# A change to a kernel

A Trainium2 kernel in raw Bass. Each change is traced through the code before it is run; then its result is given, and at the end why.

## The inputs

From the reference program:

~~~python
D_MODEL = 1024
BATCH = 1
SEQ = 1024
DEPTH = 1
DEC_BATCH = 8
DEC_SEQ = 4
PAST_LEN = 4096
PAGE_SIZE = 128
HEAD_DIM = 64
ATT_HEADS = 8
ATT_KV_HEADS = 2
ATT_REP = ATT_HEADS // ATT_KV_HEADS
CMP_BLOCK = 32
CMP_STRIDE = 16
CMP_HIDDEN = 64
SEL_BLOCK = 64
SEL_TOPN = 16
WINDOW = 512
SEL_Q_BLOCK = 64
WIN_Q_BLOCK = 128
N_BUCKETS = 32
MAX_DISTANCE = 128
SSD_HEADS = 8
SSD_HEAD_DIM = 64
SSD_GROUPS = 2
SSD_REP = SSD_HEADS // SSD_GROUPS
SSD_STATE = 64
SSD_CONV = 4
SSD_CHUNK = 128
D_ATT = ATT_HEADS * HEAD_DIM
D_SSD = SSD_HEADS * SSD_HEAD_DIM
D_MIX = D_ATT + D_SSD
D_KV = ATT_KV_HEADS * HEAD_DIM
D_CONV = D_SSD + 2 * SSD_GROUPS * SSD_STATE
D_FF = ((8 * D_MODEL // 3 + 255) // 256) * 256
OFF_KV = D_ATT
OFF_GATE = OFF_KV + 6 * D_KV
OFF_Z = OFF_GATE + 3 * ATT_HEADS
OFF_XBC = OFF_Z + D_SSD
OFF_DT = OFF_XBC + D_CONV
D_IN = OFF_DT + SSD_HEADS
RMS_EPS = 1e-6
SEL_FORCE = 1e30
kernel_name = 'hymba_nsa_ssd_step'
~~~

The reference program's inputs, by name, type and shape:

~~~text
x_prompt: float32 [1, 1024, 1024]
x_sample: float32 [8, 4, 1024]
cache_k_cmp: float32 [1, 320, 128, 2, 64]
cache_v_cmp: float32 [1, 320, 128, 2, 64]
cache_k_sel: float32 [1, 320, 128, 2, 64]
cache_v_sel: float32 [1, 320, 128, 2, 64]
cache_k_win: float32 [1, 8, 512, 2, 64]
cache_v_win: float32 [1, 8, 512, 2, 64]
state_conv: float32 [1, 8, 3, 768]
state_ssm: float32 [1, 8, 8, 64, 64]
page_table: int32 [8, 32]
norm_mix: float32 [1, 1024]
w_in: float32 [1, 1024, 2592]
q_norm: float32 [1, 64]
k_norm: float32 [1, 64]
cmp_pe: float32 [1, 2, 32, 64]
cmp_w1: float32 [1, 2, 32, 64, 64]
cmp_w2: float32 [1, 2, 64, 64]
rel_bias: float32 [32, 8]
conv_w: float32 [1, 4, 768]
conv_b: float32 [1, 768]
dt_bias: float32 [1, 8]
a_log: float32 [1, 8]
d_skip: float32 [1, 8]
ssd_norm: float32 [1, 512]
w_out: float32 [1, 1024, 1024]
norm_ffn: float32 [1, 1024]
w_gate: float32 [1, 1024, 2816]
w_up: float32 [1, 1024, 2816]
w_down: float32 [1, 2816, 1024]
~~~

## The kernel

This version passes the check below. Parts that the changes do not touch are left out, as marked.

~~~python
import math
from collections import deque, namedtuple
from contextlib import ExitStack, contextmanager
import numpy as np
import concourse.bass as bass
from concourse import mybir
from concourse.alu_op_type import AluOpType as ALU
ACT = mybir.ActivationFunctionType
AX = mybir.AxisListType
F32 = mybir.dt.float32
U32 = mybir.dt.uint32
I32 = mybir.dt.int32
P = 128
DM, SEQ, DB, DS, PAST, PAGE = 1024, 1024, 8, 4, 4096, 128
HD, NH, NG, REP = 64, 8, 2, 4
CSTRIDE, CHID, SELB, TOPN, WIN = 16, 64, 64, 15, 512
NBUCK, MAXDIST = 32, 128
DKV = NG * HD
DATT, DSSD, DCONV = NH * HD, 512, 768
# ... lines 20 to 27 left out
NT = SEQ // P
NS = DB * DS
KT = DM // P
TOK = SEQ + NS
PER = 4
B4 = 4
BIASW = 384
F32R = mybir.dt.float32r
HI, LO = 0, 1
# ... lines 37 to 60 left out
    at, out = 0, []
# ... lines 62 to 65 left out
    return np.concatenate(out, axis=1)
# ... lines 67 to 90 left out
def stage(nc, names):
    with ExitStack() as ctx:
        found = {}
        nums = []
        for name in names.split():
            count = 1
            if "*" in name:
                name, count = name.split("*")
            sems = [ctx.enter_context(nc.semaphore(f"{name}_{i}")) for i in range(int(count))]
            nums += [x.num for x in sems]
            found[name] = sems[0] if count == 1 else sems
        yield named(**found)
        with nc.Block() as block:
            @block.sync
            def _(sp):
                nums.sort()
                first = 0
                for i in range(1, len(nums) + 1):
                    if i == len(nums) or nums[i] != nums[i - 1] + 1:
                        sp.sem_clear(range(nums[first], nums[i - 1] + 1))
                        first = i
class Chain:
    def __init__(self, engine, sem):
        self.engine, self.sem, self.n = engine, sem, 0
    def __call__(self, instruction):
        self.n += 1
        instruction.then_inc(self.sem, 1)
        self.engine.wait_ge(self.sem, self.n)
        return instruction
Q_RAW, Q_UNITS = 2, 4
# ... lines 121 to 124 left out
W_RING, X_RING, EV_RING, RAW_RING = 3, 3, 3, 3
# ... lines 126 to 142 left out
        at = (g * REP + 2 * rp) * BCOPIES * BIASW + 127 - p0
        sp.dma_start(m.table[p0:p0 + BCOPIES, k % 2, :, SEQ - 256:SEQ],
                     bass.AP(m.negbias_dram.tensor, at, [[BIASW - 1, BCOPIES], [BCOPIES * BIASW, 2], [1, 256]])).then_inc(sem, 16)
def stage_project(nc, io, m):
    c = m.c
    n = NT + 1
    rows = [P] * NT + [NS]
    blocks = column_blocks()
    kind = [x[0] for x in blocks]
# ... lines 152 to 174 left out
    raw = a("w_in_raw", [P, RAW_RING, 4, P])
# ... lines 176 to 192 left out
    z_ = Region(nc, m.z_start, m.z_end)
    m.relx = z_("relx", [NBUCK + 1, NH])
    m.onehot = z_("onehot", [NBUCK + 1, BIASW])
    m.biasrow = z_("biasrow", [NH, BIASW])
    m.biasneg = z_("biasrow_negated", [NH, BIASW])
# ... lines 198 to 203 stand in the diff
    N_CMP = SEQ // CSTRIDE
    pe_rows = z_("cmp_pe_rows", [2 * CSTRIDE, 2, P])
    pe_T = z_("cmp_pe_T", [P, 2, 2 * CSTRIDE])
    w2 = z_("cmp_w2_early", [CHID, 2, HD])
    up = z_("second_half", [CHID, 2, NG, N_CMP + 2])
    hid = z_("hidden", [CHID, 2, NG, N_CMP])
# ... lines 210 to 241 left out
    with stage(nc, "x_loaded*3 raw_landed*3 first_landed*3 w_first w_hi w_ready x_root x_scaled x_turned u_whole u_hi u_ready projected taken_a "
# ... lines 243 to 266 left out
        def load_parameters(sp):
            for dst, src, sem in (
                    (m.alog[:, :], bass.AP(io.a_log.tensor, 0, [[0, P], [1, 8]]), m.params_in),
                    (m.gffn[:, :], io.norm_ffn.rearrange("o (c p) -> p (o c)", p=P), m.params_in),
# ... lines 271 to 280 stand in the diff
                def load_x(j):
# ... lines 282 to 601 left out
                def roots(i):
                    x_ = norms.index(i)
                    act.wait_ge(s.summed, x_ + 1)
                    if x_ >= 2:
                        taken(act, norms[x_ - 2])
                    nc.scalar.activation(rs[:, x_ % 2, :], SUMS[:, 0:PIECE], ACT.Sqrt, scale=1.0 / HD, bias=c("eps")).then_inc(s.rooted, 1)
# ... lines 608 to 724 left out
            def _(dve):
# ... lines 726 to 909 left out
                nc.vector.tensor_copy(raws[:, :, :, 0:3], SIDE[:, 0:6 * 24].rearrange("p (c b t) -> p c b t", c=6, b=DB)
# ... lines 911 to 917 stand in the diff
                    if i == last_item[6] + 1:
                        for h, (lo, hi) in enumerate(((0, 4), (4, 6))):
# ... lines 920 to 949 left out
    sb = Region(nc, m.work_end, m.mix_start)
# ... lines 951 to 953 left out
def by_head_pair(ap):
# ... lines 955 to 961 stand in the diff
    xe = sb("x_to_end", [P, 2, DSSD])
    xes = sb("x_to_end_s", [NS, DSSD])
# ... lines 964 to 966 left out
# ... lines 967 to 973 stand in the diff
# ... lines 974 to 978 left out
# ... lines 979 to 985 stand in the diff
    rows = [NS] + [P] * NT
    cols = [slice(SEQ, TOK)] + [slice(j * P, (j + 1) * P) for j in range(NT)]
    tile = [NT] + list(range(NT))
# ... lines 989 to 995 left out
# ... lines 996 to 1006 stand in the diff
            def _(pe):
# ... lines 1008 to 1094 left out
                def turn_out(b):
# ... lines 1096 to 1099 left out
                    if b >= 1:
                        pe.wait_ge(s.out_taken, b)
                    for i in range(2):
                        src = s0[:, b, i * P:(i + 1) * P] if b < DB else states[:, NT, i * P:(i + 1) * P]
# ... lines 1104 to 1110 stand in the diff
                        front(i)
# ... lines 1112 to 1118 left out
            def _(act):
                chain = Chain(act, s.act_c)
                def exps(i):
# ... lines 1122 to 1124 left out
                    for h in range(2):
                        act.wait_ge(s.seg_ready, 2 * i + h + 1)
                        nc.scalar.activation(seg[0:r, i % 2, 4 * h:4 * h + 4, 0:r],
                                             m.bank[SEG0 + h][0:r, 0:4 * r].rearrange("p (h l) -> p h l", h=4),
                                             ACT.Exp).then_inc(s.e_ready, 1)
                def square(i):
                    act.wait_ge(s.gated, i + 1)
                    for g in range(NG):
# ... lines 1133 to 1142 stand in the diff
                                         ACT.Copy).then_inc(s.out_taken, 1)
                act.wait_ge(s.sums_taken, 1)
                nc.scalar.activation(ex[:, :, :, :], sums[:, :, :, :], ACT.Exp)
# ... lines 1146 to 1148 left out
                for i in range(n + 1):
                    if i < n:
                        exps(i)
                    if i >= 3:
# ... lines 1153 to 1163 stand in the diff
                def steps(i):
# ... lines 1165 to 1189 left out
                for i in range(n + 1):
                    if i < n:
                        to_end(i)
                    if i + 2 < n:
# ... lines 1194 to 1199 stand in the diff
                def prologue():
                    nc.vector.tensor_tensor(strict_s[:, :], c("s_ones")[0:NS, 0:NS], tri(0), ALU.subtract)
# ... lines 1202 to 1266 left out
                def back(i):
                    r, j = rows[i], i - 1
                    if i >= 1:
# ... lines 1270 to 1282 left out
                        x.then_inc(s.sb_added, 1)
                    dve.wait_ge(s.yo_ready, i + 1)
                    nc.vector.tensor_tensor(by_head(out(i)), by_head(m.bank[YO][0:r, :]), per_head(decay(i, AC), r),
                                            ALU.mult).then_inc(s.yo_taken, 1)
# ... lines 1287 to 1297 stand in the diff
                        front(i)
                    if i == 0:
# ... lines 1300 to 1312 stand in the diff
                    for j in range(2):
                        src = io.cmp_w1[0, kv, 16 * j:16 * (j + 1), :, :].rearrange("(q s) d h -> (s d) q h", s=2)
                        sp.dma_start(w.w1[:, kv, :, j, :], src).then_inc(s.cmp_loaded, 16)
                for b in range(0, DB, 2):
# ... lines 1317 to 1327 stand in the diff
def stage_prompt_attention(nc, io, m):
    c = m.c
    assert SEQ // SELB <= 16
    sb = Region(nc, m.prompt_att_start, m.work_end)
# ... lines 1332 to 1337 left out
    U = NT * NG * 2
    negmax = sb("neg_max", [P, U, 2, 3])
    sums = sb("row_sums", [P, U, 2, 3])
    scale = sb("row_scale", [P, U, 2, 3])
    qd, units = m.qd, UNITS
    CMP, SEL, WINB = 0, 1, 2
# ... lines 1344 to 1386 left out
    with stage(nc, "gates_out gates_in tables q_loaded*2 q_split zeroed table_in*2 scored prepared exp_done rated scaled turned copied_v copied_a weighted o_taken dve_c pool_c") as s:
        def copied(engine, F):
            engine.wait_ge(s.copied_a if by_act[F] else s.copied_v, copies_before[F])
        with nc.Block() as block:
            @block.sync
            def _(sp):
# ... lines 1393 to 1405 left out
                for u in range(Q_RAW, U):
# ... lines 1407 to 1415 left out
                    if u == 14:
# ... lines 1417 to 1423 stand in the diff
                sp.wait_ge(s.gates_in, 16 * DB * NG)
# ... lines 1425 to 1497 left out
            def _(act):
                def exps(u, i):
                    t, g, rp = units[u]
                    n, branch, r = 4 * u + i, i // 2, i % 2
                    act.wait_ge(s.prepared, n + 1)
                    br, ring = (SEL, psel) if branch == 0 else (WINB, pwc)
                    p = ring[:, u % RING_P, r, 0:keys_of(t, branch)]
                    x = nc.scalar.activation(p, p, ACT.Exp, scale=-1.0, bias=negmax[:, u, r, br:br + 1],
                                             accum_out=sums[:, u, r, br:br + 1])
                    if branch == 1:
                        p = pwc[:, u % RING_P, r, CC:CC + cmp_keys(t)]
                        x = nc.scalar.activation(p, p, ACT.Exp, scale=-1.0, bias=negmax[:, u, r, CMP:CMP + 1],
                                                 accum_out=sums[:, u, r, CMP:CMP + 1])
                    x.then_inc(s.exp_done, 1)
                for u in range(U + BEHIND):
                    for i in range(4):
                        if u >= BEHIND:
                            for f in share(u - BEHIND, i):
                                if by_act[first_fill[u - BEHIND] + f]:
                                    copy(act, u - BEHIND, f)
                        if u < U:
                            exps(u, i)
# ... lines 1520 to 1553 left out
            def _(dve):
# ... lines 1555 to 1612 left out
                        ended = ends_at[u, i]
# ... lines 1614 to 1620 stand in the diff
    comp = lambda u, qs=range(8): [("comp", u, q) for q in qs]
    keys = lambda hb, js=range(8): [("keys", hb, j, b) for j in js for b in range(B4)]
# ... lines 1623 to 1632 left out
def sample_chunks():
    comp = lambda us: [("comp", u, sh, h) for u in us for sh in range(2) for h in range(2)]
# ... lines 1635 to 1665 stand in the diff
    at = {fill: f for f, fill in enumerate(order)}
# ... lines 1667 to 1675 stand in the diff
            return order[f][3] % 2 == 1 or (order[f][2] >= 4 and order[f][3] == 2)
        if kind == "comp":
            return order[f][2] % 2 == 1 or order[f][2] == 4
# ... lines 1679 to 1685 stand in the diff
        def copied(engine, f):
            engine.wait_ge(s.copied_a if ACT_FILLS[f] else s.copied_v, copies_before[f])
        def used(engine, *fill):
# ... lines 1689 to 1697 stand in the diff
                vs = io.s_v_sel.rearrange("o b t g d -> t (o b) (g d)")
# ... lines 1699 to 1705 left out
                def store(hb):
                    sp.wait_ge(s.o_ready, hb + 1)
                    for b in range(B4):
                        t0 = (hb * B4 + b) * DS
                        dst = io.o_dram[t0:t0 + DS, :].rearrange("t (g r d) -> t g r d", g=NG, r=REP)
# ... lines 1711 to 1716 stand in the diff
                                     ).then_inc(s.w2_in, 16)
                sp.dma_start(w.wk[:, :, :], window(io.cache_k_win, 0)).then_inc(s.win_k_in, 16)
                load_values(0)
                sp.wait_ge(s.turned, at["win", 0, 3] + 1)
                sp.dma_start(w.wk[:, :, :], window(io.cache_k_win, 1)).then_inc(s.win_k_in, 16)
                used(sp, "weights", 0, 9)
                load_values(1)
# ... lines 1724 to 1732 stand in the diff
                            pool.wait_ge(s.grouped, 4 * hb + 2 * h + sh + 1)
                        elif kind == "keys":
# ... lines 1735 to 1751 stand in the diff
# ... lines 1752 to 1756 left out
                    if kind == "comp":
                        u, q = hb, i
                        G = 2 * u + q // 4
# ... lines 1760 to 1786 left out
                def compress(f, u, q):
                    copied(pe, f)
                    if q == 0:
# ... lines 1790 to 1793 left out
                        elif u >= 2:
                            pe.wait_ge(s.added, 2 * u - 2)
                    mm = nc.tensor.matmul(m.bank[u % 2][:, :], m.cmp.w1[:, u % 2, q, :, :].rearrange("p j h -> p (j h)"),
                                          w.fill[:, f % SLOTS, :], start=(q == 0), stop=(q == 7))
# ... lines 1798 to 1803 stand in the diff
# ... lines 1804 to 1807 left out
                    mm.then_inc(s.projected, 1)
# ... lines 1809 to 1814 stand in the diff
                        mm = nc.tensor.matmul(m.bank[6][32 * b:32 * b + 32, 0:255], w.q[:, hb, b, :],
                                              w.kcT[:, b * 256:b * 256 + 255], start=True, stop=True)
                    mm.then_inc(s.used, 2)
# ... lines 1818 to 1914 left out
            def _(act):
# ... lines 1916 to 1922 left out
                def hidden(u):
                    act.wait_ge(s.added, 2 * u + 2)
                    if u >= 1:
# ... lines 1926 to 1931 stand in the diff
                        act.wait_ge(s.c_scored, hb)
                    nc.scalar.activation(w.kcT[:, :], w.kraw[:, hb, :], ACT.Square).then_inc(s.squared, 1)
# ... lines 1934 to 1937 left out
                def compressed_exp(hb):
# ... lines 1939 to 1941 left out
                    nc.scalar.activation(w.pc[:, 0:255], m.bank[6][:, 0:255], ACT.Exp, bias=w.nm[:, hb, 0:1],
# ... lines 1943 to 1948 stand in the diff
                                         ACT.Copy).then_inc(s.raw_taken, 1)
# ... lines 1950 to 1953 left out
                def scores_exp(hb, e):
                    act.wait_ge(s.s_ready, hb + 1)
# ... lines 1956 to 1964 stand in the diff
# ... lines 1965 to 1981 left out
            def _(dve):
                chain = Chain(dve, s.dve_c)
                def group(G, h):
                    u, sh = divmod(G, 2)
                    chunk = ("comp", u, sh, h)
                    chunk_here(dve, chunk)
                    if G >= 2:
                        dve.wait_ge(s.turned, at["comp", (G - 2) // 2, 4 * (G % 2) + 3] + 1)
# ... lines 1990 to 1995 stand in the diff
                                            ALU.add).then_inc(s.added, 1)
                    nc.vector.tensor_tensor(w.up[CHID:P, 0:255], w.up[CHID:P, 0:255], m.bank[u % 2][CHID:P, 257:512],
                                            ALU.add).then_inc(s.added, 1)
# ... lines 1999 to 2025 left out
                def compressed_weights(hb):
# ... lines 2027 to 2029 left out
# ... lines 2030 to 2035 stand in the diff
# ... lines 2036 to 2052 left out
                def first_max():
# ... lines 2054 to 2059 stand in the diff
                    i = nc.vector.tensor_tensor(
# ... lines 2061 to 2102 left out
                for f in range(n_fills + 2):
# ... lines 2104 to 2107 left out
                    if f + 3 in first_of and first_of[f + 3] >= 2:
# ... lines 2109 to 2114 stand in the diff
                        since = f - END[hb]
# ... lines 2116 to 2141 left out
                            row_scales(hb)
# ... lines 2143 to 2153 stand in the diff
    w.vn = sb("new_v", [DS, B4, 2, DKV])
# ... lines 2155 to 2161 stand in the diff
    w.pc = sb("p_cmp_s", [P, 256])
    w.imp = sb("importance", [P, 257])
    w.score = sb("score", [P, SCORES])
    w.left = sb("not_selected", [P, SCORES])
    w.top = sb("top", [P, 16])
    w.mask = sb("block_mask", [P, 64])
# ... lines 2168 to 2183 stand in the diff
    place_token_sums(nc, m, m.base_end, m.base_end + 14 * size, m.base_end + 17 * size, m.mix_start)
# ... lines 2185 to 2188 left out
    raw = nc.alloc_sbuf_tensor_at("w_out_raw", [P, KT, DM], F32, offset=m.base_end)
    wo = low("w_out", [P, 2, KT, DM], F32R)
# ... lines 2191 to 2196 left out
    rows = [P] * NT + [NS]
    four = lambda bank, r: bank[:, :].rearrange("p (k q) -> p k q", k=4)[:, :, 0:r]
    mixed_T = lambda j, h: four(m.bank[6 + h] if j == NT or h == 1 else m.mix[:, j, 0:DATT], rows[j])
    with stage(nc, "o_loaded x_loaded*3 w_loaded*8 w_hi w_split turned mT_hi mT_ready mixed h_ready h_stored h_normed "
                   "h_turned u_whole u_sum u_hi u_split h_root h_rstd act_c h_early") as s:
        with nc.Block() as block:
# ... lines 2203 to 2228 left out
            def _(act):
# ... lines 2230 to 2238 left out
                def statistics(j):
# ... lines 2240 to 2242 left out
                    nc.scalar.activation(ss[0:r, 2 + j % 2:3 + j % 2], ss[0:r, 0:1], ACT.Sqrt, scale=1.0 / DM,
                                         bias=c("eps")[0:r, :]).then_inc(s.h_root, 1)
# ... lines 2245 to 2251 stand in the diff
                    if j >= 1:
# ... lines 2253 to 2299 left out
            def _(dve):
                def mix_lo(j):
                    for h in range(2):
                        dve.wait_ge(s.mT_hi, 2 * j + h + 1)
                        nc.vector.tensor_tensor(mT[:, j % 2, LO, 4 * h:4 * h + 4, 0:rows[j]], mixed_T(j, h),
                                                mT[:, j % 2, HI, 4 * h:4 * h + 4, 0:rows[j]].bitcast(F32),
                                                ALU.subtract).then_inc(s.mT_ready, 1)
# ... lines 2307 to 2314 stand in the diff
                    if j >= 1:
# ... lines 2316 to 2353 left out
QUARTER = TOK // 4
# ... lines 2355 to 2373 left out
        for part in (HI, LO):
# ... lines 2375 to 2378 left out
    for k, (i, part) in enumerate(rest):
# ... lines 2380 to 2396 left out
    raw = [m.gate_raw, up_raw]
# ... lines 2398 to 2519 left out
            def _(pe):
                def turn(t):
                    for side in range(2):
                        for tg in range(2):
                            for p, i in enumerate(PRODUCTS):
                                if tg == 0:
                                    pe.wait_ge(s.w_split, t * 14 + 7 * side + p + 1)
                                elif side == 0:
                                    pe.wait_ge(s.u_split, p + 1)
                                pe.wait_ge(s.c_done, t * 32 + 16 * side + 8 * tg + needs[tg][i])
                                for k in range(kh):
                                    for a, b in TERMS:
                                        mm = nc.tensor.matmul(bank(tg, i), wp[side, p][:, a, k, :], m.u[tg, i, b][:, k, :],
                                                              start=(k == 0 and (a, b) == TERMS[0]),
                                                              stop=(k == kh - 1 and (a, b) == TERMS[-1]))
                                mm.then_inc(s.m_done, 1)
                with pe.Fori(0, last) as t:
                    turn(t)
                turn(last)
# ... lines 2539 to 2634 left out
def stage_ffn_down(nc, io, m):
    NC, GR, RG, RR = 512, 2, 4, G_RING
    NGR = FT // GR
    N = 2 * NGR
    sb = Region(nc, m.w_down_at, m.end)
# ... lines 2640 to 2678 left out
            def _(pool):
                for f in range(W_EARLY, FT):
                    nc.gpsimd.dma_start(m.w_down_whole[f][:, :], wd[:, f, :]).then_inc(m.w_landed[f], 16)
# ... lines 2682 to 2722 left out
            def _(act):
                def body(t, n, groups):
                    for q, (g, x) in enumerate(groups):
                        i = tile(t, n, x)
                        if n == 0 and (g, 0) == (g, x):
                            for f in range(g * GR, (g + 1) * GR):
                                act.wait_ge(m.w_landed[f], 16)
                                if f == 13:
                                    act.wait_ge(m.g_stored[1], 16 * (FT // 2))
                                nc.scalar.activation(whi[:, f, :], m.w_down_whole[f][:, :], ACT.Copy).then_inc(s.w_hi, 1)
                        landed(act, t, n, q)
                        free(act, s.used, t, n, q, RG)
                        nc.scalar.activation(gp[:, q % RG, HI, :, 0:i.rows], gr[:, q % RR, :, 0:i.rows],
                                             ACT.Copy).then_inc(s.g_hi, 1)
                rounds(act, body)
                x = tile(None, trips + 1, 0)
                act.wait_ge(s.used, N * (trips + 1) + NGR)
                for h in range(2):
                    nc.scalar.activation(sample_low[0:NS, h * NC:(h + 1) * NC], m.bank[x.banks[h]][NS:2 * NS, :],
                                         ACT.Copy).then_inc(s.sample_low, 1)
# ... lines 2743 to 2806 left out
class Region:
    def __init__(self, nc, start, end):
        self.nc, self.at, self.end = nc, start, end
    def __call__(self, name, shape, dtype=F32):
        size = int(np.prod(shape[1:])) * (2 if dtype == mybir.dt.bfloat16 else 4)
        t = self.nc.alloc_sbuf_tensor_at(name, list(shape), dtype, offset=self.at)
        self.at += -(-size // 32) * 32
        assert self.at <= self.end, (name, self.at, self.end)
        return t
class Memory:
    def __init__(self, nc):
# ... lines 2818 to 2821 left out
        sb = Region(nc, start, end)
# ... lines 2823 to 2827 left out
# ... lines 2828 to 2834 stand in the diff
# ... lines 2835 to 2838 left out
# ... lines 2839 to 2844 stand in the diff
        self.kcd = sb("kc_parts", [P, NG, SEQ // CSTRIDE], F32R)
        self.vc = sb("vc", [SEQ // CSTRIDE, DKV])
        self.sample_end = sb.at
# ... lines 2848 to 2852 left out
        self.qT_start = sb.at
# ... lines 2854 to 2861 left out
# ... lines 2862 to 2868 stand in the diff
        return self.consts[:, a:b]
def program(nc, io):
# ... lines 2871 to 2879 stand in the diff
# ... lines 2880 to 2914 left out
~~~

## The check

Each version is built for the chip and then run in the instruction-level simulator with its race detector on. The run must end, and the outputs must be finite and agree with the reference within bounds. A version can fail by a data race, a semaphore race, a deadlock, NaN or inf, wrong values, a read of memory that it has not written, or a refusal by the build. The simulator fills memory that was never written with NaN and refuses most reads of bytes that still belong to an earlier tile.

## Change 1, to the kernel above

~~~diff
--- before.py
+++ after.py
@@ -198,6 +198,7 @@
     m.pages = z_("pages", [16, 2 * DB], I32)
     m.pagef = z_("pagef", [16, 2 * DB])
     m.rowf = z_("rowf", [P, 2 * DB])
+    halff = z_("half_rows_f", [P, 2, 2 * DB])
     gain_rows = z_("gain_rows", [KT + 2, P])
     warm = z_("warm", [P, 1])
     junk = z_("junk", [P, DM], mybir.dt.bfloat16)
@@ -271,10 +272,11 @@
                     (m.convb[:, :], io.conv_b.rearrange("o (c p) -> p (o c)", p=P), m.params_in),
                     (m.dtb[:, :], bass.AP(io.dt_bias.tensor, 0, [[0, P], [1, 8]]), m.params_in),
                     (m.dskip[:, :], bass.AP(io.d_skip.tensor, 0, [[0, P], [1, 8]]), m.params_in),
+                    (m.ssdg[:, :], io.ssd_norm.rearrange("o (k p) -> p (o k)", p=P), m.params_in),
                     (m.kn[:, :], bass.AP(io.k_norm.tensor, 0, [[0, P], [1, HD]]), m.params_in),
                     *[(m.convw[:, k, :], io.conv_w[0, k, :].rearrange("(c p) -> p c", p=P), m.params_in) for k in range(4)]):
                 sp.dma_start(dst, src, allow_slow_non_contiguous=True).then_inc(sem, 16)
-        N_PARAMS = 10
+        N_PARAMS = 11
         with nc.Block() as block:
             @block.sync
             def _(sp):
@@ -911,7 +913,9 @@
                                       ).then_inc(s.state_taken, 1)
                 nc.vector.tensor_copy(pe_T[:, :, :], SIDE[:, 320:384].rearrange("p (k t) -> p k t", k=2))
                 chain(nc.vector.tensor_scalar(m.rowf[:, :], SIDE[:, 256:256 + 2 * DB], 8.0, c("p_mod"), ALU.mult, ALU.add))
-                nc.vector.tensor_copy(m.rows[:, :], m.rowf[:, :]).then_inc(s.page_row, 1)
+                nc.vector.tensor_scalar(halff[:, 0, :], m.rowf[:, :], 2.0, None, ALU.mult)
+                chain(nc.vector.tensor_scalar(halff[:, 1, :], m.rowf[:, :], 2.0, 1.0, ALU.mult, ALU.add))
+                nc.vector.tensor_copy(m.half_rows[:, :, :], halff[:, :, :]).then_inc(s.page_row, 1)
                 for i, (b, p) in enumerate(items):
                     if kind[b] == CONV and p == 2:
                         taps(b)
@@ -955,7 +959,8 @@
     return ap.rearrange("o b (i h) p n -> (h p) (o b) i n", h=2)
 def stage_ssd(nc, io, m):
     c = m.c
-    sb = Region(nc, m.qT_start, m.work_end)
+    sb = Region(nc, m.qT_start, m.work_end - (RING - EARLY) * HW_ * 4)
+    hout = sb("state_out", [P, DB + 1, 2, NG, HD])
     td = sb("dt_steps", [P, 2, 8, P])
     seg = sb("seg", [P, 2, 8, P])
     xdt = sb("xdt", [P, 2, DSSD])
@@ -967,7 +972,6 @@
     bm = sb("b_of_b", [NS, DB, P])
     states = sb("states", [P, NT + 1, 256])
     s0 = sb("state0", [P, DB, 256])
-    hout = sb("state_out", [P, DB + 1, 2, NG, HD])
     diag = sb("dskip_diag", [P, 4, P])
     db = sb("dta_of_b", [NS, DB, 8])
     sums = sb("dta_sums", [P, 3, NT, 8])
@@ -979,7 +983,7 @@
     dec = sb("decay_of_chunk", [P, NT, 4])
     dec_b = sb("decay_of_b", [P, DB, 4])
     n = NT + 1
-    ysum = sb("y_squares", [P, 3, n, NG])
+    ysum = m.ysum
     junk = sb("junk_y", [P, 256])
     AC, TOT, DIFF = 0, 1, 2
     XT, SIDE, SEG0, TURN, Y, YO, ST = 0, 1, 2, 4, 5, 6, 7
@@ -996,11 +1000,11 @@
     strict_s = sb("strict_s", [NS, NS])
     strict = lambda i: strict_s[:, :] if i == 0 else strict_p[:, :]
     hd = by_head_pair
-    BATCH = 5
+    chunks = sample_chunks()
     w = place_compression(nc, m)
     with stage(nc, "cmp_loaded padded zeroed db_ready sums_ready sums_taken ex_ready s0_turned s0_taken cm_ready cpad_ready diag_ready bm_ready "
                    "td_ready xt_ready seg_ready e_ready side_ready bt_ready m_ready xdt_ready xe_ready st_ready state_ready "
-                   "yo_ready yo_taken y_ready y_taken gated squared rstd_ready sb_ready sb_added turned_out out_taken stored "
+                   "yo_ready yo_taken y_ready y_taken gated squared sb_ready sb_added turned_out out_taken "
                    "act_c dve_c") as s:
         with nc.Block() as block:
             @block.tensor
@@ -1104,7 +1108,7 @@
                         x = nc.tensor.transpose(m.bank[TURN][:, i * P:(i + 1) * P], src, c("ident"))
                     x.then_inc(s.turned_out, 1)
                 sums_of_dta()
-                pe.wait_ge(m.ssm_loaded, 80)
+                pe.wait_ge(m.ssm_loaded, 64)
                 turn_states()
                 for i in range(n + 1):
                     if i < n:
@@ -1133,10 +1137,6 @@
                         x = nc.scalar.activation(junk[0:rows[i], :], out(i)[:, 256 * g:256 * (g + 1)], ACT.Square,
                                                  accum_out=ysum[0:rows[i], 0, i, g:g + 1])
                         chain(x)
-                def roots(a, b):
-                    chain(nc.scalar.activation(ysum[:, 1, a:b, :], ysum[:, 0, a:b, :], ACT.Ln, scale=1.0 / 256,
-                                               bias=c("eps")))
-                    nc.scalar.activation(ysum[:, 2, a:b, :], ysum[:, 1, a:b, :], ACT.Exp, scale=-0.5).then_inc(s.rstd_ready, 1)
                 def take_out(b):
                     act.wait_ge(s.turned_out, b + 1)
                     nc.scalar.activation(hout[:, b, :, :, :].rearrange("p i g n -> p (i g n)"), m.bank[TURN][:, 0:256],
@@ -1153,11 +1153,8 @@
                         take_out(i - 3)
                     if i >= 2:
                         square(i - 2)
-                        if i - 2 == BATCH - 1:
-                            roots(0, BATCH)
                 take_out(DB - 1)
                 square(n - 1)
-                roots(BATCH, n)
                 take_out(DB)
             @block.gpsimd
             def _(pool):
@@ -1194,6 +1191,8 @@
                         steps(i + 2)
                     if i >= 1:
                         gate(i - 1)
+                    if i < EARLY:
+                        gather(nc, io, m, i, chunks[i])
             @block.vector
             def _(dve):
                 chain = Chain(dve, s.dve_c)
@@ -1287,11 +1286,6 @@
                     dve.wait_ge(s.y_ready, i + 1)
                     dve.wait_ge(s.yo_taken, i + 1)
                     nc.vector.tensor_tensor(out(i), out(i), m.bank[Y][0:r, :], ALU.add).then_inc(s.y_taken, 1)
-                def finish(i):
-                    for g in range(NG):
-                        part = out(i)[:, 256 * g:256 * (g + 1)]
-                        nc.vector.scalar_tensor_tensor(part, part, ysum[0:rows[i], 2, i, g:g + 1],
-                                                       m.ssdn[0:rows[i], 256 * g:256 * (g + 1)], ALU.mult, ALU.mult)
                 prologue()
                 for i in range(n + 1):
                     if i < n:
@@ -1300,13 +1294,6 @@
                         decays()
                     if i >= 1:
                         back(i - 1)
-                    if i == n:
-                        dve.wait_ge(s.rstd_ready, 1)
-                        for k in range(BATCH):
-                            finish(k)
-                dve.wait_ge(s.rstd_ready, 2)
-                for k in range(BATCH, n):
-                    finish(k)
             @block.sync
             def _(sp):
                 for kv in range(2):
@@ -1317,11 +1304,10 @@
                     sp.wait_ge(s.out_taken, b + 2)
                     for i in range(4):
                         sp.dma_start(hd(io.s_ssm)[:, b:b + 2, i, :], hout[:, b:b + 2, i % 2, i // 2, :]
-                                     ).then_inc(s.stored, 16)
+                                     ).then_inc(m.ssd_stored, 16)
                 sp.wait_ge(s.out_taken, DB + 1)
                 for i in range(4):
-                    sp.dma_start(hd(io.p_ssm)[:, 0, i, :], hout[:, DB, i % 2, i // 2, :]).then_inc(s.stored, 16)
-                sp.wait_ge(s.stored, 16 * (4 * DB // 2 + 4))
+                    sp.dma_start(hd(io.p_ssm)[:, 0, i, :], hout[:, DB, i % 2, i // 2, :]).then_inc(m.ssd_stored, 16)
                 sp.wait_ge(s.cmp_loaded, 16 * 4)
 SUBS = PAGE // CSTRIDE
 CW = CSTRIDE * DKV
@@ -1417,7 +1403,6 @@
                         for i in range(4):
                             sp.dma_start(m.hin[:, :, i % 2, i // 2, :], by_head_pair(io.state_ssm)[:, :, i, :]
                                          ).then_inc(m.ssm_loaded, 16)
-                        sp.dma_start(m.ssdn, bass.AP(io.ssd_norm.tensor, 0, [[0, P], [1, DSSD]])).then_inc(m.ssm_loaded, 16)
                 for p0 in range(0, P, 16):
                     sample_bias_tables(p0)
                 sp.wait_ge(s.tables, 16 * 32)
@@ -1614,7 +1599,8 @@
                 for v in ended:
                     take_o(v)
 SCORES = PAST // SELB + 1
-RING = 12
+RING, EARLY = 12, 9
+SSD_STORES = 16 * (4 * DB // 2 + 4)
 SLOTS = 8
 HW_ = CSTRIDE * DKV // 2
 def sample_order():
@@ -1635,31 +1621,18 @@
     four = lambda kind, hb: [(kind, hb, h, sh, b) for h in range(2) for sh in range(2) for b in range(B4)]
     return (comp(range(11)) + four("keys", 0) + comp(range(11, 16)) + four("values", 0) + four("keys", 1) +
             four("values", 1))
-def prepare_sample_attention(nc, io, m, w):
-    with stage(nc, "zeroed dve_c") as s:
-        with nc.Block() as block:
-            @block.gpsimd
-            def _(pool):
-                nc.gpsimd.memset(w.w2[:, :, :], 0.0)
-                nc.gpsimd.memset(w.q[:, :, :, :], 0.0).then_inc(s.zeroed, 1)
-            @block.vector
-            def _(dve):
-                chain = Chain(dve, s.dve_c)
-                chain(nc.vector.tensor_copy(w.rowf[:, 0, :], m.rows[:, :]))
-                nc.vector.memset(w.hid[:, :], 0.0)
-                chain(nc.vector.tensor_scalar(w.rowf[:, 1, :], w.rowf[:, 0, :], 2.0, 1.0, ALU.mult, ALU.add))
-                nc.vector.memset(w.pc[:, :], 0.0)
-                chain(nc.vector.tensor_scalar(w.rowf[:, 0, :], w.rowf[:, 0, :], 2.0, None, ALU.mult))
-                nc.vector.memset(w.imp[:, :], 0.0)
-                nc.vector.memset(w.score[:, SCORES - 1:SCORES], 2e30)
-                nc.vector.tensor_copy(w.rows[:, :, :], w.rowf[:, :, :])
-                dve.wait_ge(s.zeroed, 1)
-                for g in range(NG):
-                    rows = slice(64 * g, 64 * g + 64)
-                    for b in range(DB):
-                        nc.vector.tensor_copy(
-                            w.q[rows, b // B4, b % B4, g * 16:g * 16 + 16].rearrange("p (t r) -> p r t", t=DS),
-                            m.qTs[rows, :, b * DS:(b + 1) * DS])
+def ring_slot(m, n):
+    return m.ring[:, (n + RING - EARLY) % RING, :]
+def gather(nc, io, m, n, chunk):
+    if chunk[0] == "comp":
+        _, u, sh, h = chunk
+        b, cache = u // 2, (io.cache_k_cmp, io.cache_v_cmp)[u % 2]
+    else:
+        kind, hb, h, sh, b = chunk
+        b, cache = hb * B4 + b, io.cache_k_sel if kind == "keys" else io.cache_v_sel
+    nc.gpsimd.indirect_dma_start(
+        ring_slot(m, n), None, cache.rearrange("o n (a s) g d -> (o n a) (s g d)", s=CSTRIDE // 2),
+        bass.IndirectOffsetOnAxis(ap=m.half_rows[:, sh, 2 * b + h:2 * b + h + 1], axis=0)).then_inc(m.ring_landed[n % RING], 16)
 def sample_attention(nc, io, m, w):
     c = m.c
     order, chunks = sample_order(), sample_chunks()
@@ -1667,9 +1640,11 @@
     chunk_at = {chunk: n for n, chunk in enumerate(chunks)}
     LAST = {at["comp", u, 7]: u for u in range(16)}
     END = [at["comp", 8 * hb + 7, 7] for hb in range(2)]
+    LAST_OF_FOURTH = at["comp", 3, 7]
     first_of = {at["comp", u, 4 * sh]: 2 * u + sh for u in range(16) for sh in range(2)}
     n_fills = len(order)
-    caches = (io.cache_k_cmp, io.cache_v_cmp)
+    ysum = m.ysum
+    scales = [(j, g) for j in range(NT + 1) for g in range(NG)]
     def by_act(f):
         kind = order[f][0]
         if kind == "keys":
@@ -1679,7 +1654,7 @@
         return f % 2 == 1
     ACT_FILLS = [by_act(f) for f in range(n_fills)]
     copies_before = [sum(1 for x in ACT_FILLS[:f + 1] if x == ACT_FILLS[f]) for f in range(n_fills)]
-    with stage(nc, "turned copied_v copied_a used grouped w2_in win_k_in win_v_in shifted added hidden_done projected "
+    with stage(nc, "zeroed q_placed turned copied_v copied_a used grouped w2_in win_k_in win_v_in shifted added hidden_done projected "
                    "taken squared k_sums k_rstd k_normed c_scored c_ready c_exp c_weights imp_done masked "
                    "raw_taken s_taken s_ready s_exp w_taken w_ready w_exp "
                    "o_ready stored dve_c act_c") as s:
@@ -1689,9 +1664,9 @@
             engine.wait_ge(s.used, at[fill] + 1)
         def chunk_here(engine, chunk):
             n = chunk_at[chunk]
-            engine.wait_ge(w.landed[n % RING], 16 * (n // RING + 1))
+            engine.wait_ge(m.ring_landed[n % RING], 16 * (n // RING + 1))
         def ring(chunk):
-            return w.ring[:, chunk_at[chunk] % RING, :]
+            return ring_slot(m, chunk_at[chunk])
         with nc.Block() as block:
             @block.sync
             def _(sp):
@@ -1711,6 +1686,7 @@
                         for g in range(NG):
                             sp.dma_start(dst[:, g, :, :], w.os[b * 32 + g * 16:b * 32 + g * 16 + 16, hb, g * HD:(g + 1) * HD]
                                          ).then_inc(s.stored, 16)
+                sp.wait_ge(s.zeroed, 1)
                 for kv in range(2):
                     for g in range(NG):
                         sp.dma_start(w.w2[64 * g:64 * g + 64, kv, g * HD:(g + 1) * HD], io.cmp_w2[0, kv, :, :]
@@ -1724,9 +1700,16 @@
                 store(0)
                 store(1)
                 sp.wait_ge(s.stored, 16 * 16)
+                sp.wait_ge(m.ssd_stored, SSD_STORES)
             @block.gpsimd
             def _(pool):
-                for n, chunk in enumerate(chunks):
+                nc.gpsimd.memset(w.w2[:, :, :], 0.0)
+                nc.gpsimd.memset(w.hid[:, 255:256], 0.0)
+                nc.gpsimd.memset(w.pc[:, 255:256], 0.0)
+                nc.gpsimd.memset(w.imp[:, 0:257:256], 0.0)
+                nc.gpsimd.memset(w.score[:, SCORES - 1:SCORES], 2e30)
+                nc.gpsimd.memset(w.q[:, :, :, :], 0.0).then_inc(s.zeroed, 1)
+                for n, chunk in list(enumerate(chunks))[EARLY:]:
                     if n >= RING:
                         kind, hb, h, sh = chunks[n - RING][:4]
                         if kind == "comp":
@@ -1735,17 +1718,7 @@
                             pool.wait_ge(s.turned, at["keys", hb, 4 * h + 2 * sh + 1, chunks[n - RING][4]] + 1)
                         else:
                             used(pool, "weights", hb, 4 * h + 2 * sh + 1)
-                    if chunk[0] == "comp":
-                        _, u, sh, h = chunk
-                        b, cache = u // 2, caches[u % 2]
-                    else:
-                        kind, hb, h, sh, b = chunk
-                        b, cache = hb * B4 + b, io.cache_k_sel if kind == "keys" else io.cache_v_sel
-                    nc.gpsimd.indirect_dma_start(
-                        w.ring[:, n % RING, :], None,
-                        cache.rearrange("o n (a s) g d -> (o n a) (s g d)", s=CSTRIDE // 2),
-                        bass.IndirectOffsetOnAxis(ap=w.rows[:, sh, 2 * b + h:2 * b + h + 1], axis=0)
-                    ).then_inc(w.landed[n % RING], 16)
+                    gather(nc, io, m, n, chunk)
             @block.tensor
             def _(pe):
                 def turn(f):
@@ -1798,6 +1771,7 @@
                     mm.then_inc(s.used, 1)
                 def project(u):
                     if u == 0:
+                        pe.wait_ge(s.zeroed, 1)
                         pe.wait_ge(s.w2_in, 16 * 4)
                     pe.wait_ge(s.hidden_done, u + 1)
                     if u >= 1:
@@ -1809,6 +1783,7 @@
                 def score_compressed(f, hb):
                     copied(pe, f - 1)
                     copied(pe, f)
+                    pe.wait_ge(s.q_placed, 1)
                     if hb:
                         pe.wait_ge(s.o_ready, 1)
                     for b in range(B4):
@@ -1926,6 +1901,13 @@
                         act.wait_ge(s.projected, u)
                     nc.scalar.activation(w.hid[:, 0:255], w.up[:, 0:255], ACT.Silu,
                                          bias=m.cmp_pre[:, u % 2:u % 2 + 1]).then_inc(s.hidden_done, 1)
+                def ssd_roots():
+                    chain(nc.scalar.activation(ysum[:, 1, :, :], ysum[:, 0, :, :], ACT.Ln, scale=1.0 / 256, bias=c("eps")))
+                    chain(nc.scalar.activation(ysum[:, 2, :, :], ysum[:, 1, :, :], ACT.Exp, scale=-0.5))
+                def ssd_scale(j, g):
+                    r, tile = (NS, NT) if j == 0 else (P, j - 1)
+                    part = m.mix[0:r, tile, DATT + 256 * g:DATT + 256 * (g + 1)]
+                    nc.scalar.activation(part, part, ACT.Copy, scale=ysum[0:r, 2, j, g:g + 1])
                 def squares(hb):
                     act.wait_ge(s.taken, 8 * hb + 7)
                     if hb:
@@ -1943,6 +1925,8 @@
                                          accum_out=w.sum[:, hb, 0:1]).then_inc(s.c_exp, 1)
                 def raw_scores(hb, j):
                     used(act, "keys", hb, j, 3)
+                    if hb == 0 and j == 0:
+                        act.wait_ge(m.ssd_stored, SSD_STORES)
                     if hb:
                         weights_turned(act, 7)
                     nc.scalar.activation(w.ss[:, DS + j * 512:DS + (j + 1) * 512], m.bank[(j + 1) % 2][:, :],
@@ -1956,9 +1940,12 @@
                     part = w.ss[:, (DS + 1024 * e if e else 0):DS + 1024 * (e + 1)]
                     nc.scalar.activation(part, part, ACT.Exp, bias=w.nm[:, hb, 2:3],
                                          accum_out=w.sum[:, hb, 2 + e:3 + e]).then_inc(s.s_exp, 1)
+                ssd_roots()
                 for f in range(n_fills):
                     if ACT_FILLS[f]:
                         copy(act, f)
+                        if f >= 16 and scales:
+                            ssd_scale(*scales.pop(0))
                     if f - 2 in LAST:
                         shift(LAST[f - 2])
                     if f - 3 in LAST:
@@ -1990,6 +1977,15 @@
                     nc.vector.tensor_copy(w.xr[:, G % 2, h, :].rearrange("p (g s d) -> p g s d", g=NG, s=8),
                                           ring(chunk).rearrange("p (s g d) -> p g s d", g=NG, s=8)
                                           ).then_inc(s.grouped, 1)
+                def place_queries():
+                    dve.wait_ge(s.zeroed, 1)
+                    for g in range(NG):
+                        rows = slice(64 * g, 64 * g + 64)
+                        for b in range(DB):
+                            x = nc.vector.tensor_copy(
+                                w.q[rows, b // B4, b % B4, g * 16:g * 16 + 16].rearrange("p (t r) -> p r t", t=DS),
+                                m.qTs[rows, :, b * DS:(b + 1) * DS])
+                    x.then_inc(s.q_placed, 1)
                 def add(u):
                     dve.wait_ge(s.shifted, 2 * u + 2)
                     nc.vector.tensor_tensor(w.up[0:CHID, 0:255], w.up[0:CHID, 1:256], m.bank[u % 2][0:CHID, 0:255],
@@ -2030,6 +2026,7 @@
                     chain(nc.vector.reciprocal(rs, rs))
                     nc.vector.tensor_scalar(w.pc[:, 0:255], w.pc[:, 0:255], rs, None, ALU.mult).then_inc(s.c_weights, 1)
                 def block_scores(hb):
+                    dve.wait_ge(s.zeroed, 1)
                     dve.wait_ge(s.imp_done, hb + 1)
                     chain(nc.vector.tensor_copy(w.imp[:, 1:256], m.bank[6][:, 0:255]))
                     chain(nc.vector.tensor_reduce(w.score[:, 0:64], w.imp[:, 1:257].rearrange("p (j x) -> p j x", x=4),
@@ -2054,6 +2051,8 @@
                     chain(nc.vector.tensor_reduce(w.pm[:, 0:1], w.ss[:, DS:DS + 2048], AX.X, ALU.max))
                 def take_scores(hb, j):
                     used(dve, "keys", hb, j, 3)
+                    if hb == 0 and j == 4:
+                        dve.wait_ge(m.ssd_stored, SSD_STORES)
                     if hb:
                         weights_turned(dve, 7)
                     v = w.ss[:, DS + j * 512:DS + (j + 1) * 512]
@@ -2109,6 +2108,8 @@
                         group(first_of[f + 3], 1)
                     if f - 2 in LAST:
                         add(LAST[f - 2])
+                    if f == LAST_OF_FOURTH:
+                        place_queries()
                     if f - 6 in LAST:
                         take(LAST[f - 6])
                     for hb in range(2):
@@ -2143,11 +2144,11 @@
                         if f == at["weights", hb, 9] + 2:
                             combine(hb)
 def stage_sample_attention(nc, io, m):
-    sb = Region(nc, m.sample_end, m.work_end)
+    sb = Region(nc, m.sample_end, m.work_end - RING * HW_ * 4)
     w = Buffers()
-    w.ring = sb("cache_ring", [P, RING, HW_])
     w.xr = sb("rows_grouped", [P, 2, 2, HW_])
     w.fill = sb("turned", [P, SLOTS, 512])
+    w.kraw = sb("kc_s", [P, 2, 1024])
     w.ss = sb("scores_s", [P, PAST + DS])
     w.wk = sb("win_k", [P, B4, 4 * DKV])
     w.wv = sb("win_v", [P, B4, 4 * DKV])
@@ -2155,7 +2156,6 @@
     w.w2 = sb("cmp_w2_both", [P, 2, NG * HD])
     w.up = sb("second_half_s", [P, 256])
     w.hid = sb("hidden_s", [P, 256])
-    w.kraw = sb("kc_s", [P, 2, 1024])
     w.kcT = sb("kcT_s", [P, 1024])
     w.vc = sb("vc_s", [P, 2, B4, 2, DKV])
     w.kst = sb("kc_stats_s", [P, 48])
@@ -2168,16 +2168,11 @@
     w.sw = sb("p_win_s", [P, WIN + DS])
     w.os = sb("out_s", [P, 2, P])
     w.q = sb("q_by_sequence", [P, 2, B4, 32])
-    w.rowf = sb("half_rows_f", [P, 2, 2 * DB])
-    w.rows = sb("half_rows", [P, 2, 2 * DB], U32)
     w.nm = sb("neg_max_s", [P, 2, 3])
     w.pm = sb("part_max_s", [P, 6])
     w.sum = sb("row_sums_s", [P, 2, 7])
     w.rs = sb("row_scale_s", [P, 2, 3])
-    prepare_sample_attention(nc, io, m, w)
-    with ExitStack() as ctx:
-        w.landed = [ctx.enter_context(nc.semaphore(f"ring_landed_{i}")) for i in range(RING)]
-        sample_attention(nc, io, m, w)
+    sample_attention(nc, io, m, w)
 def stage_finish_mixer(nc, io, m):
     c = m.c
     size = KT // 2 * QUARTER * 4
@@ -2245,7 +2240,8 @@
                 mix_hi(0)
                 for k in range(KT):
                     act.wait_ge(s.w_loaded[k], 16)
-                    nc.scalar.activation(wo[:, HI, k, :], raw[:, k, :], ACT.Copy).then_inc(s.w_hi, 1)
+                    gain = m.ssdg[:, k - 4:k - 3] if k >= 4 else 1.0
+                    nc.scalar.activation(wo[:, HI, k, :], raw[:, k, :], ACT.Copy, scale=gain).then_inc(s.w_hi, 1)
                 for j in range(n + 1):
                     if j + 1 < n:
                         mix_hi(j + 1)
@@ -2307,8 +2303,12 @@
                 mix_lo(0)
                 for k in range(KT):
                     dve.wait_ge(s.w_hi, k + 1)
-                    nc.vector.tensor_tensor(wo[:, LO, k, :], raw[:, k, :], wo[:, HI, k, :].bitcast(F32),
-                                            ALU.subtract).then_inc(s.w_split, 1)
+                    if k < 4:
+                        x_ = nc.vector.tensor_tensor(wo[:, LO, k, :], raw[:, k, :], wo[:, HI, k, :].bitcast(F32), ALU.subtract)
+                    else:
+                        x_ = nc.vector.scalar_tensor_tensor(wo[:, LO, k, :], raw[:, k, :], m.ssdg[:, k - 4:k - 3],
+                                                            wo[:, HI, k, :].bitcast(F32), ALU.mult, ALU.subtract)
+                    x_.then_inc(s.w_split, 1)
                 for j in range(n + 1):
                     if j + 1 < n:
                         mix_lo(j + 1)
@@ -2828,7 +2828,7 @@
         self.dtb = sb("dtb", [P, 8])
         self.alog = sb("alog", [P, 8])
         self.dskip = sb("dskip", [P, 8])
-        self.rows = sb("rows", [P, 2 * DB], U32)
+        self.ssdg = sb("ssd_gain", [P, DSSD // P])
         self.srow = sb("srow", [P, 132])
         self.gates = sb("gates", [P, NT + 1, 3 * NH])
         self.gate_rows = sb("gate_rows", [P, 2, 3])
@@ -2839,6 +2839,8 @@
         self.qTs = sb("qTs", [P, REP, NS])
         self.ksTs = sb("ksTs", [P, NS])
         self.kwTs = sb("kwTs", [P, NS])
+        self.half_rows = sb("half_rows", [P, 2, 2 * DB], U32)
+        self.ysum = sb("y_squares", [P, 3, NT + 1, NG])
         self.dt_start = sb.at
         self.dt = sb("dt", [P, NT + 1, 16])
         self.cmp_pre = sb("cmp_pe_sum", [P, 2])
@@ -2862,7 +2864,7 @@
         self.mix_start = end - (NT + 1) * DM * 4
         self.work_end = self.mix_start - 8960
         self.mix = nc.alloc_sbuf_tensor_at("mix", [P, NT + 1, DM], F32, offset=self.mix_start)
-        self.ssdn = self.mix[:, NT, 0:DSSD]
+        self.ring = nc.alloc_sbuf_tensor_at("cache_ring", [P, RING, HW_], F32, offset=self.work_end - RING * HW_ * 4)
         self.hin = self.mix[:, 0:DB, DATT:DATT + 4 * HD].rearrange("p b (i g d) -> p b i g d", i=2, g=NG)
     def c(self, name):
         a, b = CONST_COLS[name]
@@ -2871,9 +2873,11 @@
     m = Memory(nc)
     with (nc.semaphore("bias_in") as m.bias_in,
           nc.semaphore("params_in") as m.params_in, nc.semaphore("gate_in") as m.gate_in,
-          nc.semaphore("q_first") as m.q_first, nc.semaphore("ssm_loaded") as m.ssm_loaded):
+          nc.semaphore("q_first") as m.q_first, nc.semaphore("ssm_loaded") as m.ssm_loaded,
+          nc.semaphore("ssd_stored") as m.ssd_stored):
         with ExitStack() as ctx:
             several = lambda name, n: [ctx.enter_context(nc.semaphore(f"{name}_{i}")) for i in range(n)]
+            m.ring_landed = several("ring_landed", RING)
             m.g_stored, m.g_landed, m.w_landed = several("g_stored", 2), several("g_landed", G_RING), several("w_landed", FT)
             for f in STAGES:
                 f(nc, io, m)
~~~

### Trace

1. The hunks, in order.
- Project: `halff` tile, an `m.ssdg` load, `N_PARAMS` 10→11; `m.half_rows` replaces `m.rows`.
- SSD: region end lowered, `hout` first, `ysum = m.ysum`; `roots`, `finish`, `rstd_ready` and `stored` go; `ssm_loaded` 80→64; nine early `gather` calls on Pool; stores count on `m.ssd_stored`.
- Prompt attention: the `ssdn` load goes.
- Sample: `EARLY = 9`; `ring_slot` and `gather` added; `prepare_sample_attention` removed; memsets move to Pool with `zeroed`; `place_queries` with `q_placed`; ACT gets `ssd_roots` and `ssd_scale`; waits on `ssd_stored`; `kraw` moves before `ss`; the ring leaves the region.
- Finish: SSD gain folded into `wo` HI and LO.
- Memory and program: `ssdg`, `half_rows`, `ysum`, `m.ring`; 13 long-lived semaphores.

2. Row indices. `halff[:, 0, :]` is 2·rowf and `halff[:, 1, :]` is 2·rowf+1, the values the removed `w.rowf` held. `rowf` is chained before both. The second write is chained before the copy to U32; the first stands before it on the same engine, and the Trainium skill states strict FIFO for VectorE. `page_row` now follows the copy. Its waiters are left out. `gather` reads `m.half_rows` in a later stage, after the block has ended.

3. Parameters. `ssdg` is [128, 4] = `DSSD // P` columns, and `(o k p)` holds 512 values. One more DMA matches 10→11. `ssm_loaded` loses one DMA of five: 4·16 = 64, which the new wait names.

4. Ring counts. `m.ring_landed[n % RING]` is raised once for n=0..8 in SSD, and once for n=9..11 in the sample stage without a reuse wait. Chunk 12 uses semaphore 0 again, after the old consumer wait. `chunk_here` asks for 16·(n//12+1): 16 for n=0, 32 for n=12. Each physical slot (n+3)%12 also repeats every 12 chunks, so the reuse distance is right. These semaphores sit outside `stage`, so no clear falls between the stages. The counts close.

5. Ring addresses. `HW_` = 16·128/2 = 1024, so a slot has 4096 bytes and `m.ring` covers [work_end−49152, work_end). Chunk 0 goes to slot 3, chunk 4 to slot 7, chunk 8 to slot 11. The early gathers therefore write [work_end−36864, work_end). The SSD region is `Region(nc, m.qT_start, m.work_end - (RING - EARLY) * HW_ * 4)`, which ends at work_end−12288. Only slots 9, 10 and 11 are kept out of it; slots 3..8, 24576 bytes, remain allocatable by SSD tiles. The `Region` assertion compares only with its own end and does not see `m.ring`.

6. Does an SSD tile reach these slots? Printed SSD tiles in bytes: hout 9216, td 8192, seg 8192, xdt 4096, xe 4096, xes 2048, bm 4096, states 9216, s0 8192, diag 2048, db 256, sums 768, dec 128, dec_b 128, junk 1024, strict_s 128: 61824. Lines 964–966, 974–978 and 989–995 are left out and declare more: `ex` and `strict_p` are used but not printed. The start `qT_start` is left out too.

7. A bound on the room. The sample region's printed tiles up to `ss` start at sample_end+16384+16384+8192 = +40960, and `ss` ends at about +57376. The waits before `ss` writes show that `hout`, at `qT_start`, is meant to lie in `ss`, so `qT_start` is at or above about sample_end+40960. Printed sample tiles sum to about 100 KB, to which 49152 of ring is added. With no large slack, work_end−qT_start is at most about 109 KB and slot 3 begins about 72 KB above `qT_start`. Known SSD tiles take about 62 KB, and several hidden declarations follow. An overlap by the tail tiles is plausible but not certain.

8. If they overlap, is anything ordering the accesses? The Pool loop does `if i < EARLY: gather(nc, io, m, i, chunks[i])` after `gate(i - 1)`. The first gather is issued at i=0, while `back`, `exps` and `square` for later items still run on other engines. `gather` itself has no wait, and its DMA is asynchronous. Tail tiles such as `dec`, `dec_b` and `junk` live through the whole loop: `square` writes `junk` up to item 8. No printed line orders chunk 0 with them.

9. `hout` stores outlive SSD. They number 4 pairs·4 + 4 = 20 DMAs, 320 = `SSD_STORES`. ACT waits for 320 at `raw_scores(0, 0)`, DVE at `take_scores(0, 4)`, and sync at its end. Those are the first writers of the two halves of `ss` from column `DS` on if ACT takes j<4, which `first_max` over 2048 columns agrees with. Their exact bytes depend on `qT_start`, left out.

10. Moved memsets. `hid` column 255, `pc` column 255 and `imp` columns 0 and 256 are cleared and the last `score` column is set to 2e30; the other columns are written by `hidden`, `compressed_exp` and `block_scores`. PE waits for `zeroed` before projection 0, DVE before block scores and before `place_queries`, sync before the `w2` DMA. `q_placed` is raised on DVE's last copy, and PE waits for it at `score_compressed`. Pool signals `zeroed` before any of its own waits, so no cycle forms.

11. SSD scaling. `ssd_roots` chains Ln then Exp, then 18 `ssd_scale` calls follow ACT copies from f=16 on. Item 0 maps to tile NT with 32 rows, as in `rows`/`tile`. Rows 32..127 of item 0 in `ysum` were read by the removed `roots` too; whatever fills them is in lines left out. The scale operand is a [r, 1] SBUF pointer, which the Trainium skill's ACTIVATE page accepts.

12. Finish. For k≥4 HI is raw·gain, and LO is raw·gain − HI, with the same `ssdg` column. w_out rows 512..1023 are the SSD features, so moving the gain to the weight preserves the product.

13. Weighing. The row indices, counts, stores and numerics hold on the printed lines. The weak point is step 5: the region gives back `RING - EARLY` slots where nine are written early. If the hidden tiles push the SSD allocation past work_end−36864, gathers overwrite live tiles with no order, and the race detector meets that first. Should the tiles end lower, the version passes. The forecast is a data race, held with moderate confidence.

Verdict before the run: it fails with a data race (chance of passing: 45 in 100).

### Result

The version passed the check. It also gave the right result on a Trainium2 chip.

## Why change 1 passed

A near version failed with a data race:

~~~text
RaceCondition: Serialization hazard (Pool instruction with Q7 core 4 reading SBUF partitions 64-79 then Pool instruction with Q7 core 0 reading SBUF partitions 64-79): the earlier instruction completes at semaphore $115 >= 16 and engine Pool has only waited for $115 >= 0 when the current instruction issues; two Q7 cores both reading, or both writing, the same 16 SBUF partitions at the same time can corrupt data and hang the Pool engine (seen on trn2 hardware). Make the Pool engine wait for the earlier instruction's completion before it issues the current one.
Earlier instruction:
[cut]
~~~

From that version to this one (the hunks that bear on the fault; one other is left out):

~~~diff
--- before.py
+++ after.py
@@ -1703,12 +1704,4 @@
             @block.gpsimd
             def _(pool):
-                def place_queries():
-                    for g in range(NG):
-                        rows = slice(64 * g, 64 * g + 64)
-                        for b in range(DB):
-                            x = nc.gpsimd.tensor_copy(
-                                w.q[rows, b // B4, b % B4, g * 16:g * 16 + 16].rearrange("p (t r) -> p r t", t=DS),
-                                m.qTs[rows, :, b * DS:(b + 1) * DS])
-                    x.then_inc(s.q_placed, 1)
                 nc.gpsimd.memset(w.w2[:, :, :], 0.0)
                 nc.gpsimd.memset(w.hid[:, 255:256], 0.0)
@@ -1718,7 +1711,4 @@
                 nc.gpsimd.memset(w.q[:, :, :, :], 0.0).then_inc(s.zeroed, 1)
                 for n, chunk in list(enumerate(chunks))[EARLY:]:
-                    if n == RING:
-                        pool.wait_ge(s.zeroed, 1)
-                        place_queries()
                     if n >= RING:
                         kind, hb, h, sh = chunks[n - RING][:4]
@@ -1988,4 +1978,13 @@
                                           ring(chunk).rearrange("p (s g d) -> p g s d", g=NG, s=8)
                                           ).then_inc(s.grouped, 1)
+                def place_queries():
+                    dve.wait_ge(s.zeroed, 1)
+                    for g in range(NG):
+                        rows = slice(64 * g, 64 * g + 64)
+                        for b in range(DB):
+                            x = nc.vector.tensor_copy(
+                                w.q[rows, b // B4, b % B4, g * 16:g * 16 + 16].rearrange("p (t r) -> p r t", t=DS),
+                                m.qTs[rows, :, b * DS:(b + 1) * DS])
+                    x.then_inc(s.q_placed, 1)
                 def add(u):
                     dve.wait_ge(s.shifted, 2 * u + 2)
@@ -2110,4 +2109,6 @@
                     if f - 2 in LAST:
                         add(LAST[f - 2])
+                    if f == LAST_OF_FOURTH:
+                        place_queries()
                     if f - 6 in LAST:
                         take(LAST[f - 6])
~~~

The easiest place to break was the move of `prepare_sample_attention`'s work into a stage where Pool already has gathers in flight. `place_queries` copies with `rows = slice(64 * g, 64 * g + 64)`; for g=1 the operand starts at partition 64. On Pool the cores are counted from that start, so core 0 would read `m.qTs` on 64-79.

The near version did exactly that with `nc.gpsimd.tensor_copy` at `n == RING`, after waiting only for `s.zeroed`. The message names core 4 reading 64-79, completing at 16, then core 0 reading them. The earlier instruction is cut; a completion of 16 fits a `gather`, likely its read of `m.half_rows` from partition 0.

This version issues the copies as `nc.vector.tensor_copy`, after `dve.wait_ge(s.zeroed, 1)`, and PE takes `q_placed`. The Pool operands printed in this stage, memsets and gather indices, start at partition 0. The deciding rule, two cores on the same 16 partitions, comes from the message. In the kernel before the change the copies were also on VectorE.

The run also showed no race at the early ring slots. SSD tiles likely end below slot 3.

The trace in hindsight. Steps 5 to 8 drove the forecast. The slot arithmetic is right: `m.work_end - (RING - EARLY) * HW_ * 4` leaves slots 3 to 8 unguarded. But step 7's "at most about 109 KB" holds only if the sample region has no slack, which no printed line shows. Even so, the 72 KB it leaves below slot 3 exceed the 61824 printed SSD bytes, so it showed no overlap.

A lower bound on the room, which tests for a fit, was also within reach. If `hout` lies inside `ss`, as the `ssd_stored` waits imply, `qT_start` is at most about sample_end+48160. The printed sample tiles total about 100672 bytes, so slot 3 starts at or above about sample_end+112960. That leaves at least about 64800 bytes for the 61824 printed SSD bytes. Only about 2976 bytes are then assured for the tiles in the lines left out, so the printed code settles neither a fit nor an overlap, and step 8 built a race on an overlap not established.

Step 10 checked `zeroed` and `q_placed` and placed the copies on DVE, but did not ask what that choice of engine avoids, namely how Pool's cores would map to `m.qTs[rows, :, ...]`. That is the near version's fault; the passing version does not have it.

To carry over. When partition-sliced copies move into a stage where Pool has unwaited gathers, check the engine and each operand's start partition: a Pool copy starting at 64 puts core 0 on partitions that core 4 of a start-0 instruction may still be reading. An overlap in space is shown only when the tiles exceed an upper bound on the room, and a fit only when they stay within a lower bound.
